# A change to a kernel

A Trainium2 kernel in Tile. Each change is traced through the code before it is run; then its result is given, and at the end why.

## The inputs

From the reference program:

~~~python
D_MODEL = 1024
BATCH = 1
SEQ = 1024
DEPTH = 1
DEC_BATCH = 1
DEC_SEQ = 256
PAST_LEN = 128
D_PLE = 256
D_CONV = D_MODEL // 2
D_RWKV = D_MODEL // 2
HEAD_SIZE = 64
N_HEADS = D_RWKV // HEAD_SIZE
LORA_W = 64
LORA_A = 64
LORA_G = 128
D_FF = 11 * D_MODEL // 4
NORM_EPS = 1e-6
GN_EPS = HEAD_SIZE * 1e-5
IN_SIZES = (D_CONV, D_CONV, D_CONV, D_RWKV, D_RWKV, D_RWKV,
            LORA_W + LORA_A, LORA_W + LORA_A, LORA_G, D_MODEL, D_MODEL)
IN_COLS = sum(IN_SIZES)
kernel_name = 'hybrid_bidir_conv_rwkv7_encoder'
_drawn_inputs = setup_inputs
def setup_inputs(seed: int = 0) -> dict:
    key = jax.random.key(seed)
    ks = iter(jax.random.split(key, 48))
    L = DEPTH
    def nrm(shape, scale):
        return scale * jax.random.normal(next(ks), shape, jnp.float32)
    def gain(shape):
        return 1.0 + nrm(shape, 0.05)
    return {
        'x_prompt': nrm((BATCH, SEQ, D_MODEL), 1.0),
        'x_sample': nrm((DEC_BATCH, DEC_SEQ, D_MODEL), 1.0),
        'p_prompt': nrm((DEPTH, BATCH, SEQ, D_PLE), 1.0),
        'p_sample': nrm((DEPTH, DEC_BATCH, DEC_SEQ, D_PLE), 1.0),
        'norm_mix_pre': gain((L, D_MODEL)),
        'norm_mix_post': gain((L, D_MODEL)),
        'norm_ffn_pre': gain((L, D_MODEL)),
        'norm_ffn_post': gain((L, D_MODEL)),
        'norm_ple_post': gain((L, D_MODEL)),
        'w_in': nrm((L, D_MODEL, IN_COLS), D_MODEL ** -0.5),
        'conv_w': nrm((L, 3, D_CONV), 3 ** -0.5),
        'conv_b': nrm((L, D_CONV), 0.02),
        'w_branch_a': nrm((L, D_CONV, D_MODEL), D_CONV ** -0.5),
        'shift_mu': jax.random.uniform(next(ks), (L, 2, LORA_W + LORA_A), jnp.float32, 0.2, 0.8),
        'decay_w0': -3.0 + nrm((L, 2, D_RWKV), 1.5),
        'decay_w2': nrm((L, 2, LORA_W, D_RWKV), 0.1),
        'iclr_a0': nrm((L, 2, D_RWKV), 0.5),
        'iclr_a2': nrm((L, 2, LORA_A, D_RWKV), LORA_A ** -0.5),
        'gate_g2': nrm((L, LORA_G, D_RWKV), LORA_G ** -0.5),
        'k_k': 0.85 + nrm((L, D_RWKV), 0.05),
        'k_a': 1.0 + nrm((L, D_RWKV), 0.05),
        'r_k': nrm((L, N_HEADS, HEAD_SIZE), 0.1),
        'gn_w': gain((L, D_RWKV)),
        'gn_b': nrm((L, D_RWKV), 0.02),
        'w_branch_b': nrm((L, D_RWKV, D_MODEL), D_RWKV ** -0.5),
        'w_out': nrm((L, D_MODEL, D_MODEL), D_MODEL ** -0.5),
        'w_up': nrm((L, D_MODEL, 2 * D_FF), D_MODEL ** -0.5),
        'ffn_conv_w': nrm((L, 3, 2 * D_FF), 3 ** -0.5),
        'ffn_conv_b': nrm((L, 2 * D_FF), 0.02),
        'w_down': nrm((L, D_FF, D_MODEL), D_FF ** -0.5),
        'w_ple': nrm((L, D_PLE, D_MODEL), D_PLE ** -0.5),
        'w_ple_gate': nrm((L, D_MODEL, D_MODEL), D_MODEL ** -0.5),
    }
def setup_inputs(seed=0):
    import zlib
    import numpy as np
    out = dict(_drawn_inputs(seed))
    spreads = {}
    factors = {'conv_b': 4.466,
     'decay_w2': 3.699,
     'k_k': 3.633,
     'k_a': 3.395,
     'gn_w': 3.322,
     'gn_b': 8.0,
     'ffn_conv_b': 3.845}
    for name, (base, spread) in spreads.items():
        noise = np.random.default_rng([zlib.crc32(name.encode()), seed]).standard_normal(out[name].shape)
        drawn = base * np.exp(spread * noise) if base else spread * noise
        out[name] = __import__('jax').numpy.asarray(drawn.astype(out[name].dtype))
    for name, factor in factors.items():
        out[name] = (out[name] * factor).astype(out[name].dtype)
    return out
~~~

## The kernel

This version passes the check below. Parts that the changes do not touch are left out, as marked.

~~~python
import numpy as np
import concourse.bass as bass
import concourse.tile as tile
from concourse import mybir
F32 = mybir.dt.float32
F32R = mybir.dt.float32r
AF = mybir.ActivationFunctionType
ALU = mybir.AluOpType
PSUM = bass.MemoryType.PSUM
DRAM = bass.MemoryType.DRAM
D = 1024
T = 1280
NT = 10
NCH = 20
DC = 512
FF = 2816
TTS = ((0, 512), (512, 512), (1024, 256))
SEQS = ((0, 1024), (1024, 256))
EXPC = float(np.exp(-0.5))
OFF = dict(hc=0, b=512, c=1024, r=1536, k=2048, v=2560, zf=3072, zb=3200, gd=3328,
           gc=3456, gr=4480)
C_ID = 0
C_MQ = (128, 192)
C_MS = (256, 320)
C_WI = 384
C_IND = C_WI + 256
C_EARLY = C_IND + 2
# ... lines 28 to 30 left out
def constants():
# ... lines 32 to 36 left out
    c[:, C_MQ[0]:C_MQ[0] + 64] = s <= t
    c[:, C_MS[0]:C_MS[0] + 64] = s < t
    c[:, C_MQ[1]:C_MQ[1] + 64] = s >= t
    c[:, C_MS[1]:C_MS[1] + 64] = s > t
    c[:, C_SCAN:C_SCAN + 1300] = (np.arange(1300) % 65 != 0)[None, :]
    wi = np.zeros((128, 8, 32))
    for r in range(4):
        for cc in range(8):
            wi[r * 32:(r + 1) * 32, cc, 4 * cc + r] = 1
    c[:, C_WI:C_WI + 256] = wi.reshape(128, 256)
    for hp in range(4):
        for j in range(2):
            c[2 * hp + j, C_EB + hp * 128 + j * 64:C_EB + hp * 128 + (j + 1) * 64] = 1
# ... lines 50 to 52 left out
class B:
    def __init__(self, tc, I, O):
        self.tc, self.nc, self.I, self.O = tc, tc.nc, I, O
    def sb(self, pool, shape, dt=F32, tag=None, bufs=None):
        kw = {} if bufs is None else dict(bufs=bufs)
        return pool.tile(shape, dt, name=tag, tag=tag, **kw)
    def split(self, x, hi, lo, lo_eng=None):
        nc = self.nc
        nc.scalar.copy(hi, x)
        (lo_eng or nc.vector).tensor_tensor(lo, x, hi.bitcast(F32), ALU.subtract)
    def weight(self, pool, src, tag, bufs, lo_eng=None, raws=2, dma=None):
        nc = self.nc
        K, M = src.shape
        kt = K // 128
        raw = self.sb(pool, [128, kt, M], F32, "raw", raws)
        lo = self.sb(pool, [128, kt, M], F32R, tag + "l", bufs)
        hi = self.sb(pool, [128, kt, M], F32R, tag + "h", bufs)
        (dma or nc.sync).dma_start(raw, src.rearrange("(k p) m -> p k m", p=128))
        self.split(raw, hi, lo, lo_eng)
        return hi, lo
    def mm3(self, out, nk, st, mv, start=True, stop=True):
        nc = self.nc
        for k in range(nk):
            sh, sl = st(k)
            mh, ml = mv(k)
            nc.tensor.matmul(out, sh, mh, start=start and k == 0, stop=False)
            nc.tensor.matmul(out, sh, ml, start=False, stop=False)
            nc.tensor.matmul(out, sl, mh, start=False, stop=stop and k == nk - 1)
    def rsqrt(self, pool, ms, n, tag):
# ... lines 82 to 95 stand in the diff
        ss = self.sb(pool, [128, 1], F32, tag + "ss")
        nc.scalar.activation(junk, x, AF.Square, accum_out=ss)
        ms = self.sb(pool, [128, 1], F32, tag + "ms")
        nc.vector.tensor_scalar(ms, ss, 1.0 / D, 1e-6, ALU.mult, ALU.add)
        return self.rsqrt(pool, ms, 1, tag)
def build(tc, I, O, dbg=None, upto=99):
    b = B(tc, I, O)
    nc = tc.nc
    sb = b.sb
    V, A, G, PE, SP = nc.vector, nc.scalar, nc.gpsimd, nc.tensor, nc.sync
    def tok(name, i, n=1):
        if i < 8:
            return I[name + "_prompt"][0, i * 128:(i + n) * 128, :]
        return I[name + "_sample"][0, (i - 8) * 128:(i - 8 + n) * 128, :]
    def to_in(d, nm, hp, t, w=128):
        SP.dma_start(d_in[d][hp * 128:(hp + 1) * 128, :, IN[nm][0]:IN[nm][1]], t.rearrange("p (g t) -> p g t", t=w))
    def dump(name, ap):
        if dbg is not None and name in dbg:
            SP.dma_start(dbg[name], ap)
    open_pools = {}
    def pool(name, bufs=1, space=None, side=None):
        kw = {}
        if space is not None:
            kw["space"] = space
        if side is not None:
            kw["side"] = side
        cm = tc.tile_pool(name=name, bufs=bufs, **kw)
# ... lines 123 to 125 left out
    def close(*ps):
        for p in ps:
            open_pools.pop(id(p)).__exit__(None, None, None)
# ... lines 129 to 131 left out
    IN = dict(L=(0, 130), kd=(130, 258), nb=(258, 386), kk=(386, 514), r=(514, 642))
    d_v, d_g = dram([2, T, 256], "d_v"), dram([2, T, 256], "d_g")
    d_y = [dram([2, T, 256], f"d_y{d}") for d in range(2)]
    d_ob = dram([T, DC], "d_ob")
    d_yc = dram([DC, T], "d_yc")
    d_th = [dram([D, T], "d_thc"), dram([D, T], "d_thr")]
    d_x1 = dram([T, D], "d_x1")
    cp = pool("cp")
    cst = sb(cp, [128, C_EARLY], F32, "cst")
    SP.dma_start(cst, I["consts"][:, 0:C_EARLY])
    ident = cst[:, C_ID:C_ID + 128]
    ind = cst[:, C_IND:C_IND + 2]
    bon = sb(cp, [128, NT, 8], F32, "bon")
# ... lines 145 to 151 left out
    for i in range(NT):
# ... lines 153 to 155 left out
        rs = b.rms(p0, x, xs, "n0")
        V.scalar_tensor_tensor(xs, x, rs, gmix, ALU.mult, ALU.mult)
        for j in range(2):
            ps = sb(pt, [128, 4, 128], F32, "tp", 2)
# ... lines 160 to 168 left out
    PC, at = {}, 0
# ... lines 170 to 176 left out
    ps = sb(pt, [128, 4, 128], F32, "tp", 2)
    PE.transpose(ps[:, 0, 0:at], prow[0:at, :], ident[0:at, 0:at])
    V.tensor_copy(pcol[:, 0:at], ps[:, 0, 0:at])
    pc = lambda name, i: pcol[:, PC[name] + i:PC[name] + i + 1]
# ... lines 181 to 184 left out
    wp = pool("wp", 1, side="right")
    p1 = pool("p1", 1, side="right")
    def w_in(off, m=128):
        return I["w_in"][0, :, off:off + m]
    def block_cm(src, nbuf=2):
        hi, lo = b.weight(wp, src, "w", nbuf)
        ps = sb(pm, [128, 3 * 512], F32, "mm")
# ... lines 192 to 198 left out
    for d in range(2):
        lo = sb(p1, [128, DC], F32R, f"lwl{d}")
        hi = sb(p1, [128, DC], F32R, f"lwh{d}")
        raw = sb(p1, [128, DC], F32, "t2", 1)
# ... lines 203 to 208 left out
    for d in range(2):
        ps = block_cm(w_in(OFF["zf" if d == 0 else "zb"]))
# ... lines 211 to 216 left out
        for (s0, n), po in zip(SEQS, PADO):
            A.copy(z[:, po:po + n], ps[:, s0:s0 + n])
            sh = po - 1 if d == 0 else po + 1
# ... lines 220 to 226 left out
    psn = sb(pt, [128, NT, 8], F32, "tp", 2)
    for hp in range(4):
        ps = block_cm(w_in(OFF["k"] + hp * 128))
        k = sb(p1, [128, T], F32, f"k{hp}")
        A.copy(k, ps[:, 0:T])
        kk = sb(p1, [128, T], F32, f"kk{hp}")
# ... lines 233 to 242 left out
    psr = sb(pm, [128, 3 * 512], F32, "mm")
# ... lines 244 to 248 left out
    for hp in range(4):
        ps = sb(pm, [128, 3 * 512], F32, "mm")
# ... lines 251 to 255 left out
    psn = sb(pt, [128, NT, 8], F32, "tp", 2)
    for hp in range(4):
        ps = block_cm(w_in(OFF["r"] + hp * 128))
# ... lines 259 to 267 left out
    for d in range(2):
        for hp in range(4):
            hs = slice(hp * 128, (hp + 1) * 128)
            for which in range(2):
                rows = slice(64 * which, 64 * which + 64)
                ps = sb(pm, [128, 3 * 512], F32, "mm")
# ... lines 274 to 276 left out
                if which == 0:
                    L = sb(p1, [128, NCH, 65], F32, "o5", 4)
                    lo = 1 if d == 0 else 0
                    z0 = 0 if d == 0 else 64
                    V.memset(L[:, :, z0:z0 + 1], 0.0)
                    A.activation(L[:, :, lo:lo + 64], ps[:, 0:T].rearrange("p (c t) -> p c t", t=64), AF.Tanh,
                                 bias=half[:, 4 * d + hp:4 * d + hp + 1], scale=0.5)
                    V.tensor_scalar(L[:, :, lo:lo + 64], L[:, :, lo:lo + 64], 1.0, None, ALU.add)
                    Lf = L.rearrange("p c t -> p (c t)")
                    Lv = Lf if d == 0 else Lf[:, ::-1]
                    V.tensor_tensor_scan(Lv, scan_mask, Lv, 0.0, ALU.mult, ALU.add)
                    to_in(d, "L", hp, Lf, 130)
                else:
                    a = sb(p1, [128, T], F32, "o5", 4)
                    A.activation(a, ps[:, 0:T], AF.Tanh, bias=half[:, 8 + 4 * d + hp:8 + 4 * d + hp + 1], scale=0.5)
                    kd = sb(p1, [128, T], F32, "o5", 4)
                    V.tensor_scalar(kd, a, half[:, 16 + hp:17 + hp], half[:, 20 + hp:21 + hp], ALU.mult, ALU.add)
                    V.tensor_tensor(kd, kd, ks[hp], ALU.mult)
                    to_in(d, "kd", hp, kd)
                    V.tensor_scalar(a, a, -0.5, -0.5, ALU.mult, ALU.add)
                    V.tensor_tensor(a, a, kks[hp], ALU.mult)
                    to_in(d, "nb", hp, a)
    ps = block_cm(w_in(OFF["gd"]))
    gl = sb(p1, [128, T], F32R, "zl0")
    gh = sb(p1, [128, T], F32R, "zh0")
    g32 = sb(p1, [128, T], F32, "o5", 4)
    A.activation(g32, ps[:, 0:T], AF.Tanh, scale=0.5)
    V.tensor_scalar(g32, g32, 0.5, 0.5, ALU.mult, ALU.add)
    b.split(g32, gh, gl)
    g2l = sb(p1, [128, DC], F32R, "lwl0")
    g2h = sb(p1, [128, DC], F32R, "lwh0")
    raw = sb(p1, [128, DC], F32, "t2", 1)
    for par in range(2):
        SP.dma_start(raw[:, par * 256:(par + 1) * 256].rearrange("p (h v) -> p h v", v=64),
                     I["gate_g2"][0].rearrange("k (h p v) -> p k h v", p=2, v=64)[par])
    b.split(raw, g2h, g2l)
    for i in range(NT):
        tk = slice(i * 128, (i + 1) * 128)
        ps = sb(pt, [128, DC], F32, "tp", 2)
        b.mm3(ps, 1, lambda k: (gh[:, tk], gl[:, tk]), lambda k: (g2h, g2l))
        gt = sb(p1, [128, DC], F32, "o5", 4)
        A.copy(gt, ps)
        SP.dma_start(d_g[:, tk, :].rearrange("q t m -> t q m"), gt.rearrange("t (q m) -> t q m", q=2))
    close(p1, wp, pm, pt)
    pmm = pool("pmm", 2, PSUM)
    pg = pool("pg", 2, PSUM)
# ... lines 323 to 344 stand in the diff
                self.begin()
            for (t0, n), po in zip(TTS, PADS):
                ps = sb(pmm, [128, 512], F32, "mm")[:, 0:n]
                for k in range(8):
                    mm3(ps, (hi[:, k, :], lo[:, k, :]), ucm(t0, n)(k), k, 7)
# ... lines 350 to 370 stand in the diff
                for j in range(2):
                    tk = slice((2 * i2 + j) * 128, (2 * i2 + j + 1) * 128)
                    for k in range(8):
                        hi, lo = self.w[k // 4]
                        mm3(ps[:, j, :], (U[:, k, 0, tk], U[:, k, 1, tk]), (hi[:, k % 4, :], lo[:, k % 4, :]), k, 7)
                        yield 0.33
                vt = sb(wk, [128, 2, 256], F32, "gth", 2)
                A.copy(vt, ps)
                A.dma_start(d_v[self.par, i2 * 256:(i2 + 1) * 256, :].rearrange("(j p) m -> p j m", p=128), vt)
    def conv(i):
        def begin_hc():
            cv["p"] = sb(wk, [128, 1284], F32, "cvp", 1)
            for c in (0, 1025, 1026, 1283):
                G.memset(cv["p"][:, c:c + 1], 0.0)
# ... lines 385 to 398 stand in the diff
                Block(OFF["b"] + i * 128, ev_b, begin_b)]
    def gate(which, j):
        def ev(ps, t0, n, po):
            t = sb(wk, [128, 512], F32, "gth", 2)
# ... lines 403 to 501 stand in the diff
        S = st[n]
        Ut = sb(wk, [128, 32, 32], F32, "U", 1)
        for r in range(4):
            SP.dma_start(Ut[r * 32:(r + 1) * 32], S["dA"])
        W = S["W"] = sb(wk, [128, 8, 32], F32, "W", 1)
        G.tensor_copy(W, cst[:, C_WI:C_WI + 256].rearrange("p (c j) -> p c j", c=8))
        for i in (range(31) if d == 0 else range(31, 0, -1)):
            cs = slice(0, i // 4 + 1) if d == 0 else slice(i // 4, 8)
            js = slice(i + 1, 32) if d == 0 else slice(0, i)
            nc_, nj = cs.stop - cs.start, js.stop - js.start
            tm = sb(wk, [128, 8, 32], F32, "tm", 1)
            G.tensor_tensor(tm[:, cs, js], W[:, cs, i:i + 1].broadcast_to((128, nc_, nj)),
                            Ut[:, i:i + 1, js].broadcast_to((128, nc_, nj)), ALU.mult)
            G.tensor_tensor(W[:, cs, js], W[:, cs, js], tm[:, cs, js], ALU.add)
    def quads(d):
        b1, b2 = (0, 1) if d == 0 else (1, 0)
        c1, c2 = slice(b1 * 32, b1 * 32 + 32), slice(b2 * 32, b2 * 32 + 32)
        r1 = [slice(par * 64 + b1 * 32, par * 64 + b1 * 32 + 32) for par in range(2)]
        r2 = [slice(par * 64 + b2 * 32, par * 64 + b2 * 32 + 32) for par in range(2)]
        return c1, c2, r1, r2
    def b_back(n):
        d, g = steps[n]
        S = st[n]
        Mt, W = MT[n % 2], S["W"]
        c1, c2, r1, r2 = quads(d)
        dW = dr.tile([32, 32, 32], F32, name="dW", tag="dW", bufs=2)
        for r in range(4):
            SP.dma_start(dW.rearrange("u (c r) j -> r u c j", r=4)[r], W[r * 32:(r + 1) * 32])
# ... lines 530 to 542 stand in the diff
        c1, c2, r1, r2 = quads(d)
        ps = sb(pa, [128, 8, 32], F32, "x")
# ... lines 545 to 551 stand in the diff
        d, g = steps[n]
        S, Mt = st[n], MT[n % 2]
        c1, c2, r1, r2 = quads(d)
# ... lines 555 to 561 stand in the diff
        return (0, 1) if steps[n][0] == 0 else (1, 0)
# ... lines 563 to 645 stand in the diff
    items = [VBlock(0), VBlock(1)]
    for i in range(4):
        items += conv(i)
# ... lines 649 to 739 stand in the diff
        return
    pt = pool("pt3", 2, PSUM)
    pm = pool("pm3", 2, PSUM)
    ab = pool("ab", 1, side="left")
    gp = pool("gp", 1, side="right")
    wp = pool("wp3", 1, side="right")
    p3 = pool("p3", 1, side="right")
    ych, ycl = sb(ab, [128, 4, T], F32R, "ych"), sb(ab, [128, 4, T], F32R, "ycl")
    obh, obl = sb(ab, [128, 4, T], F32R, "obh"), sb(ab, [128, 4, T], F32R, "obl")
    for i in range(4):
        yc = sb(p3, [128, T], F32, "th", 4)
        SP.dma_start(yc, d_yc[i * 128:(i + 1) * 128, :])
        b.split(yc, ych[:, i, :], ycl[:, i, :])
    for i in range(NT):
        tk = slice(i * 128, (i + 1) * 128)
        o = sb(p3, [128, DC], F32, "ob", 3)
        SP.dma_start(o, d_ob[tk, :])
        ps = sb(pt, [128, 4, 128], F32, "tp")
        for k in range(4):
            PE.transpose(ps[:, k, :], o[:, k * 128:(k + 1) * 128], ident)
        A.copy(obh[:, :, tk], ps)
        V.tensor_tensor(obl[:, :, tk], ps, obh[:, :, tk].bitcast(F32), ALU.subtract)
    MG = [sb(gp, [128, 8, 2, n], F32R, f"MG{q}") for q, (t0, n) in enumerate(TTS)]
    for j in range(8):
        js = slice(j * 128, (j + 1) * 128)
        pss, ths = [], []
        for which, (wn, xh, xl) in enumerate((("w_branch_a", ych, ycl), ("w_branch_b", obh, obl))):
            hi, lo = b.weight(wp, I[wn][0, :, js], "w", 3, raws=3)
            th = sb(p3, [128, T], F32, "th", 4)
            SP.dma_start(th, d_th[which][js, :])
            ps = sb(pm, [128, 3 * 512], F32, "mm")
            for t0, n in TTS:
                b.mm3(ps[:, t0:t0 + n], 4, lambda k: (hi[:, k, :], lo[:, k, :]),
                      lambda k: (xh[:, k, t0:t0 + n], xl[:, k, t0:t0 + n]))
            V.scalar_tensor_tensor(th, th, 1.0, ps[:, 0:T], ALU.add, ALU.mult)
            ths.append(th)
        V.tensor_tensor(ths[0], ths[0], ths[1], ALU.add)
        for q, (t0, n) in enumerate(TTS):
            A.mul(MG[q][:, j, 0, :], ths[0][:, t0:t0 + n], 0.5)
            V.scalar_tensor_tensor(MG[q][:, j, 1, :], ths[0][:, t0:t0 + n], 0.5, MG[q][:, j, 0, :].bitcast(F32), ALU.mult, ALU.subtract)
    close(p3, wp, ab)
    wo = pool("wo", 1, side="left")
    p4 = pool("p4", 1, side="right")
    gpost, gffn = sb(p4, [128, D], F32, "gpost"), sb(p4, [128, D], F32, "gffn")
    SP.dma_start(gpost, I["norm_mix_post"].broadcast_to((128, D)))
    SP.dma_start(gffn, I["norm_ffn_pre"].broadcast_to((128, D)))
    wos = []
    for k in range(8):
        lo, hi = sb(wo, [128, D], F32R, f"wol{k}"), sb(wo, [128, D], F32R, f"woh{k}")
        raw = sb(p4, [128, D], F32, "raw", 3)
# ... lines 790 to 793 left out
    def to_u2(q):
# ... lines 795 to 797 left out
        for i in range(t0 // 128, (t0 + n) // 128):
            tk = slice(i * 128 - t0, (i + 1) * 128 - t0)
            for j in range(2):
                ps = sb(pt, [128, 4, 128], F32, "tp")
# ... lines 802 to 806 left out
    for i in range(NT):
        q = 0 if i < 4 else 1 if i < 8 else 2
        tk = slice(i * 128 - TTS[q][0], (i + 1) * 128 - TTS[q][0])
        x = sb(p4, [128, D], F32, "x", 2)
        SP.dma_start(x, tok("x", i))
        ps = sb(pm, [128, 3 * 512], F32, "mm")
# ... lines 813 to 817 left out
        rs = b.rms(p4, ps[:, 0:D], xs, "n1")
# ... lines 819 to 821 left out
        rs = b.rms(p4, x, xs, "n2")
# ... lines 823 to 837 left out
    ps = sb(pd, [128, 512], F32, "dn")
# ... lines 839 to 842 left out
    def up_block(cb):
        hi, lo = b.weight(p5, I["w_up"][0, :, cb * 128:(cb + 1) * 128], "w", 2, G, 4)
        ps = sb(pm, [128, 3 * 512], F32, "mm")
# ... lines 846 to 855 left out
    for q0 in range(0, NK, 2):
        acts, wds = [], []
        for kb in (q0, q0 + 1):
# ... lines 859 to 866 left out
            lo, hi = sb(p5, [128, D], F32R, "wdl", 2), sb(p5, [128, D], F32R, "wdh", 2)
            raw = sb(p5, [128, D], F32, "raw", 4)
# ... lines 869 to 871 left out
        for i in range(NT):
            tk = slice(i * 128, (i + 1) * 128)
# ... lines 874 to 891 left out
    for k in range(2):
        raw = sb(p6, [128, D], F32, "raw", 3)
# ... lines 894 to 896 left out
    for h in range(2):
        w = sb(gp, [128, 8, 2, 512], F32R, f"MG{h}")
        for k in range(0, 8, 2):
            raw = sb(p6, [128, D], F32, "raw", 3).rearrange("p (k m) -> p k m", k=2)
# ... lines 901 to 903 left out
    for i in range(NT):
        tk = slice(i * 128, (i + 1) * 128)
# ... lines 906 to 911 left out
        ps = sb(pt, [128, 4, 128], F32, "tp")
# ... lines 913 to 917 left out
        rs = b.rms(p6, f[:, i, :], t, "n3")
# ... lines 919 to 922 left out
            ps = sb(pt, [128, 4, 128], F32, "tp")
# ... lines 924 to 930 left out
            pl = sb(pm, [128, 512], F32, "mm")
            b.mm3(pl, 2, lambda k: (pT[:, k, 0, :], pT[:, k, 1, :]), lambda k: (wph[:, k, hs], wpl[:, k, hs]))
            ps = sb(pm, [128, 512], F32, "mm")
# ... lines 934 to 937 left out
        rs = b.rms(p6, t, f[:, i, :], "n4")
# ... lines 939 to 950 left out
def kernel(**inputs):
# ... lines 952 to 954 left out
    arrays, I, O = {}, {}, {}
    for name in _INS:
        a = np.ascontiguousarray(inputs[name])
        arrays[f"in_{name}"] = a
        I[name] = nc.dram_tensor(f"in_{name}", a.shape, mybir.dt.from_np(a.dtype), kind="ExternalInput").ap()
    c = constants()
    arrays["in_consts"] = c
    I["consts"] = nc.dram_tensor("in_consts", c.shape, F32, kind="ExternalInput").ap()
    for name, shape in _OUTS:
        O[name] = nc.dram_tensor(f"out_{name}", shape, F32, kind="ExternalOutput").ap()
# ... lines 965 to 968 left out
~~~

## The check

Each version is built for the chip and then run in the instruction-level simulator with its race detector on. The run must end, and the outputs must be finite and agree with the reference within bounds. A version can fail by a data race, a semaphore race, a deadlock, NaN or inf, wrong values, a read of memory that it has not written, or a refusal by the build. The simulator fills memory that was never written with NaN and refuses most reads of bytes that still belong to an earlier tile. Tile gives a tile its slot at its first write; tiles of one tag take their slots in the order in which the code first writes them, while other ready work may be reordered; a deadlock over slots is found when the kernel is built. The race detector takes semaphore waits and drains, with what follows from them, as order. Queue order serves between TensorE's matmuls and transposes, except in the row-tile case below; on another engine it does not order a compute instruction's write after an earlier compute instruction's read, whatever the distance. It also counts as data races, when nothing orders them, two engines on one PSUM bank and 32-partition quadrant, reads included; two matmuls from different row tiles of one tiling mode into one bank and quadrant; and two Pool instructions in which different Q7 cores both read or both write the same 16 partitions, the cores being counted from each operand's start partition. A wait on an engine's compute instruction covers its earlier compute instructions. Most reads of SBUF or PSUM bytes last written under another tensor's name are refused, padding included.

## Change 1, to the kernel above

~~~diff
--- before.py
+++ after.py
@@ -82,14 +82,16 @@
         nc = self.nc
         s = self.sb(pool, [128, n], F32, tag + "s")
         nc.scalar.activation(s, ms, AF.Sqrt)
+        return self.newton(pool, ms, s, n, tag, nc.vector)
+    def newton(self, pool, ms, s, n, tag, V):
         r = self.sb(pool, [128, n], F32, tag + "r")
-        nc.vector.reciprocal(r, s)
+        V.reciprocal(r, s)
         q = self.sb(pool, [128, n], F32, tag + "q")
-        nc.vector.tensor_tensor(q, r, r, ALU.mult)
-        nc.vector.tensor_tensor(q, q, ms, ALU.mult)
-        nc.vector.tensor_scalar(q, q, -0.5, 1.5, ALU.mult, ALU.add)
+        V.tensor_tensor(q, r, r, ALU.mult)
+        V.tensor_tensor(q, q, ms, ALU.mult)
+        V.tensor_scalar(q, q, -0.5, 1.5, ALU.mult, ALU.add)
         o = self.sb(pool, [128, n], F32, tag + "o")
-        nc.vector.tensor_tensor(o, r, q, ALU.mult)
+        V.tensor_tensor(o, r, q, ALU.mult)
         return o
     def rms(self, pool, x, junk, tag):
         nc = self.nc
@@ -323,22 +325,33 @@
     pa = pool("pa", 1, PSUM)
     wp = pool("wp2", 1, side="right")
     wk = pool("wk", 1, side="right")
-    def mm(*a, **k):
-        tc.keep_in_program_order(PE.matmul(*a, **k))
-    def tp(*a, **k):
-        tc.keep_in_program_order(PE.transpose(*a, **k))
+    class Pin:
+        def __init__(self, e):
+            self.e = e
+        def __getattr__(self, nm):
+            f = getattr(self.e, nm)
+            return lambda *a, **k: tc.keep_in_program_order(f(*a, **k))
+    PE0, V0, A0, G0, SP0 = PE, V, A, G, SP
+    PE, V, A, G, SP = (Pin(e) for e in (PE, V, A, G, SP))
     def mm3(out, st_, mv, k, last):
         (sh, sl), (mh, ml) = st_, mv
-        mm(out, sh, mh, start=k == 0, stop=False)
-        mm(out, sh, ml, start=False, stop=False)
-        mm(out, sl, mh, start=False, stop=k == last)
+        PE.matmul(out, sh, mh, start=k == 0, stop=False)
+        PE.matmul(out, sh, ml, start=False, stop=False)
+        PE.matmul(out, sl, mh, start=False, stop=k == last)
     PADS = (1, 513, 1027)
     cv = {}
     class Block:
+        parts, us = 1, 13.0
         def __init__(self, off, evac, begin=None):
             self.off, self.evac, self.begin = off, evac, begin
-        def load(self):
-            self.w = b.weight(wp, w_in(self.off), "w", 2, dma=A)
+        def load(self, _):
+            self.raw = sb(wp, [128, 8, 128], F32, "raw", 2)
+            A.dma_start(self.raw, w_in(self.off).rearrange("(k p) m -> p k m", p=128))
+        def split(self, _):
+            self.w = sb(wp, [128, 8, 128], F32R, "wh", 2), sb(wp, [128, 8, 128], F32R, "wl", 2)
+            A.copy(self.w[0], self.raw)
+            yield
+            V.tensor_tensor(self.w[1], self.raw, self.w[0].bitcast(F32), ALU.subtract)
         def units(self):
             hi, lo = self.w
             if self.begin:
@@ -350,21 +363,24 @@
                     yield n / 512 * 0.65
                 self.evac(ps, t0, n, po)
     class VBlock:
+        parts, us = 2, 26.0
         def __init__(self, par):
-            self.par = par
-        def load(self):
+            self.par, self.raw, self.w = par, [], []
+        def load(self, kb):
             src = I["w_in"][0, :, OFF["v"]:OFF["v"] + DC].rearrange("(k p) (h q v) -> q k p h v", p=128, q=2, v=64)[self.par]
-            self.w = []
-            for kb in range(2):
-                raw = sb(wp, [128, 4, 256], F32, "raw", 2)
-                if kb == 0:
-                    lo, hi = sb(wp, [128, 4, 256], F32R, "wl", 2), sb(wp, [128, 4, 256], F32R, "wh", 2)
-                else:
-                    lo, hi = sb(wk, [128, 4, 256], F32R, "cvp", 1), sb(wk, [128, 4, 256], F32R, "cvy", 1)
-                for k in range(4):
-                    SP.dma_start(raw[:, k, :].rearrange("p (h v) -> p h v", v=64), src[kb * 4 + k])
-                b.split(raw, hi, lo)
-                self.w.append((hi, lo))
+            raw = sb(wp, [128, 4, 256], F32, "raw", 2)
+            for k in range(4):
+                SP.dma_start(raw[:, k, :].rearrange("p (h v) -> p h v", v=64), src[kb * 4 + k])
+            self.raw.append(raw)
+        def split(self, kb):
+            if kb == 0:
+                hi, lo = sb(wp, [128, 4, 256], F32R, "wh", 2), sb(wp, [128, 4, 256], F32R, "wl", 2)
+            else:
+                hi, lo = sb(wk, [128, 4, 256], F32R, "cvy", 1), sb(wk, [128, 4, 256], F32R, "cvp", 1)
+            A.copy(hi, self.raw[kb])
+            yield
+            V.tensor_tensor(lo, self.raw[kb], hi.bitcast(F32), ALU.subtract)
+            self.w.append((hi, lo))
         def units(self):
             for i2 in range(5):
                 ps = sb(pmm, [128, 2, 256], F32, "mm")
@@ -385,14 +401,15 @@
         def begin_b():
             p = cv["p"]
             y = cv["y"] = sb(wk, [128, 1284], F32, "cvy", 1)
-            V.tensor_scalar(y[:, 1:1283], p[:, 1:1283], pc("conv_w", 4 + i), pc("conv_b", i), ALU.mult, ALU.add)
-            V.scalar_tensor_tensor(y[:, 1:1283], p[:, 0:1282], pc("conv_w", i), y[:, 1:1283], ALU.mult, ALU.add)
-            V.scalar_tensor_tensor(y[:, 1:1283], p[:, 2:1284], pc("conv_w", 8 + i), y[:, 1:1283], ALU.mult, ALU.add)
+            side([lambda: V.tensor_scalar(y[:, 1:1283], p[:, 1:1283], pc("conv_w", 4 + i), pc("conv_b", i), ALU.mult, ALU.add),
+                  lambda: V.scalar_tensor_tensor(y[:, 1:1283], p[:, 0:1282], pc("conv_w", i), y[:, 1:1283], ALU.mult, ALU.add),
+                  lambda: V.scalar_tensor_tensor(y[:, 1:1283], p[:, 2:1284], pc("conv_w", 8 + i), y[:, 1:1283], ALU.mult, ALU.add)])
         def ev_hc(ps, t0, n, po):
             A.copy(cv["p"][:, po:po + n], ps)
         def ev_c(ps, t0, n, po):
             V.tensor_tensor(cv["p"][:, po:po + n], ps, cv["p"][:, po:po + n], ALU.mult)
         def ev_b(ps, t0, n, po):
+            run_side()
             V.tensor_tensor(cv["y"][:, po:po + n], ps, cv["y"][:, po:po + n], ALU.mult)
             SP.dma_start(d_yc[i * 128:(i + 1) * 128, t0:t0 + n], cv["y"][:, po:po + n])
         return [Block(OFF["hc"] + i * 128, ev_hc, begin_hc), Block(OFF["c"] + i * 128, ev_c),
@@ -403,99 +420,128 @@
             A.activation(t[:, 0:n], ps, AF.Tanh, scale=0.5)
             A.dma_start(d_th[which][j * 128:(j + 1) * 128, t0:t0 + n], t[:, 0:n])
         return Block(OFF["gc" if which == 0 else "gr"] + j * 128, ev)
+    sides = []
+    def side(fs):
+        sides.extend(fs)
+    def run_side(n=1000):
+        for _ in range(min(n, len(sides))):
+            sides.pop(0)()
     class Fill:
         def __init__(self, items):
             self.items, self.at, self.cur, self.debt = items, 0, None, 0.0
-            self.left = sum(26.0 if isinstance(x, VBlock) else 13.0 for x in items)
-            items[0].load()
+            self.left = sum(x.us for x in items)
+            self.q = [(x, p) for x in items for p in range(x.parts)]
+            self.nl = self.ns = 0
+        def load_next(self):
+            if self.nl < len(self.q):
+                x, p = self.q[self.nl]
+                x.load(p)
+                self.nl += 1
+        def split_next(self):
+            if self.ns < len(self.q):
+                x, p = self.q[self.ns]
+                yield from x.split(p)
+                self.ns += 1
+                self.load_next()
         def run(self, us):
             self.debt += us
+            since = 0.0
             while self.debt > 0:
                 if self.cur is None:
                     if self.at == len(self.items):
                         self.debt = 0.0
+                        run_side()
                         return
-                    self.cur = self.items[self.at].units()
+                    x = self.items[self.at]
+                    self.cur = x.units()
                     self.at += 1
-                    if self.at < len(self.items):
-                        self.items[self.at].load()
+                    nxt = self.items[self.at].parts if self.at < len(self.items) else 0
+                    self.todo = [self.split_next() for _ in range(nxt)]
+                    self.n = 0
                 t = next(self.cur, None)
                 if t is None:
                     self.cur = None
                     continue
+                self.n += 1
+                if self.n >= 4 and self.n % 4 == 0 and self.todo:
+                    if next(self.todo[0], self) is self:
+                        self.todo.pop(0)
                 self.debt -= t
                 self.left -= t
-    LS = [sb(wk, [128, 2, 8, 128], F32, f"LS{i}") for i in range(3)]
-    ZL = [sb(wk, [128, 2, 8, 128], F32, f"ZL{i}") for i in range(2)]
+                since += t
+                if since > 0.9:
+                    run_side(1)
+                    since = 0.0
+    LS = [sb(wk, [128, 3, 8, 64], F32, f"LS{i}") for i in range(3)]
+    ZL = [sb(wk, [128, 2, 8, 128], F32, f"ZL{i}") for i in range(3)]
     MT = [sb(wk, [128, 8, 64], F32, f"MT{i}") for i in range(2)]
-    for i in range(3):
-        for par in range(2):
-            vr, qo = slice((1 - par) * 64, (2 - par) * 64), (1 - par) * 64
-            G.memset(LS[i][vr, par, :, qo:qo + 64], 0.0)
     steps = [(0, g) for g in range(10)] + [(1, g) for g in (7, 6, 5, 4, 3, 2, 1, 0, 9, 8)]
+    N = len(steps)
     st = {}
     vv = lambda t, g, par: t[par, g * 128:(g + 1) * 128, :].rearrange("(c t) m -> t c m", c=2)
     u4 = lambda t: t.rearrange("p (h c) t -> p h c t", c=2)
     halves = [slice(0, 64), slice(64, 128)]
     def load_x(n):
+        if n >= N:
+            return
         d, g = steps[n]
         st[n] = dict(X=sb(wk, [128, 4, 642], F32, "X", 1))
         SP.dma_start(st[n]["X"], d_in[d][:, g, :].rearrange("(h p) x -> p h x", p=128))
     def load_v(n):
+        if n >= N:
+            return
         d, g = steps[n]
         SV = st[n]["SV"] = sb(wk, [128, 2, 2, 4, 64], F32, "SV", 2)
         for par in range(2):
             SP.dma_start(SV[halves[1 - par], :, par].rearrange("t c h v -> t c (h v)"), vv(d_v, g, par))
-    def a1_prep(n):
+    def a_prep(n):
+        if n >= N:
+            return []
         d, g = steps[n]
         S = st[n]
         ld = {nm: S["X"][:, :, lo:hi].rearrange("p h (c t) -> p h c t", c=2) for nm, (lo, hi) in IN.items()}
         inc, prv = (slice(1, 65), slice(0, 64)) if d == 0 else (slice(0, 64), slice(1, 65))
-        P = S["P"] = sb(wk, [128, 8, 65], F32, "P", 2)
+        P = S["P"] = sb(wk, [128, 8, 65], F32, "P", 3)
         Pi = sb(wk, [128, 8, 64], F32, "Pi", 1)
-        A.activation(u4(Pi), ld["L"][:, :, :, inc], AF.Exp, scale=EXPC / 2)
-        A.activation(u4(P), ld["L"], AF.Exp, scale=-EXPC / 2)
-        K = S["K"] = sb(wk, [128, 8, 192], F32, "K", 1)
+        K = S["K"] = sb(wk, [128, 8, 128], F32, "K", 1)
         L = LS[n % 3]
-        for par in range(2):
-            rw, co = halves[par], par * 64
-            V.tensor_tensor(u4(K[rw, :, 128 * par:128 * par + 64]), ld["nb"][rw], u4(Pi[rw]), ALU.mult)
-            V.tensor_tensor(u4(L[rw, par, :, co:co + 64]), ld["kk"][rw], u4(P[rw, :, prv]), ALU.mult)
-        V.tensor_tensor(u4(K[:, :, 64:128]), ld["kd"], u4(Pi), ALU.mult)
-        for par in range(2):
-            rw, qo = halves[par], (1 - par) * 64
-            V.tensor_tensor(u4(L[rw, par, :, qo:qo + 64]), ld["r"][rw], u4(P[rw, :, inc]), ALU.mult)
         S["AT"] = sb(wk, [128, 8, 64], F32, "AT", 2)
         S["dA"] = dr.tile([32, 32, 32], F32, name="dA", tag="dA", bufs=2)
-    def a1_gram(n, par):
+        fs = [lambda: A.activation(u4(Pi), ld["L"][:, :, :, inc], AF.Exp, scale=EXPC / 2),
+              lambda: A.activation(u4(P), ld["L"], AF.Exp, scale=-EXPC / 2)]
+        for par in range(2):
+            rw, co, qo = halves[par], par * 64, (1 - par) * 64
+            fs += [lambda rw=rw, co=co: V.tensor_tensor(u4(K[rw, :, co:co + 64]), ld["nb"][rw], u4(Pi[rw]), ALU.mult),
+                   lambda rw=rw, qo=qo: V.tensor_tensor(u4(K[rw, :, qo:qo + 64]), ld["kd"][rw], u4(Pi[rw]), ALU.mult),
+                   lambda rw=rw, par=par: V.tensor_tensor(u4(L[rw, par]), ld["kk"][rw], u4(P[rw, :, prv]), ALU.mult)]
+        fs.append(lambda: V.tensor_tensor(u4(L[:, 2]), ld["r"], u4(P[:, :, inc]), ALU.mult))
+        fs.append(lambda: load_x(n + 1))
+        return fs
+    def a_gram(n, par, h):
         d, g = steps[n]
         S = st[n]
-        K, L, AT, dA = S["K"], LS[n % 3], S["AT"], S["dA"]
-        MS = cst[:, C_MS[d]:C_MS[d] + 64].unsqueeze(1).broadcast_to((128, 8, 64))
-        rw, ow, co = halves[par], halves[1 - par], par * 64
-        ps = sb(pg, [128, 8, 64], F32, "g")
-        for u in range(8):
-            mm(ps[:, u, :], K[rw, u, co:co + 128], L[rw, par, u, co:co + 64], start=True, stop=True)
-        V.tensor_tensor(AT[rw], ps[rw], MS[rw], ALU.mult)
-        for h in range(2):
-            q = par * 2 + h
-            SP.dma_start(dA[q * 8:q * 8 + 8].rearrange("u s t -> s u t"), AT[q * 32:q * 32 + 32, :, h * 32:h * 32 + 32])
-        V.tensor_tensor(L[ow, par, :, co:co + 64], ps[ow], MS[ow], ALU.mult)
-    def a2_q(n, par):
-        d, g = steps[n]
-        K, L, Zl = st[n]["K"], LS[n % 3], ZL[n % 2]
-        MQ = cst[:, C_MQ[d]:C_MQ[d] + 64].unsqueeze(1).broadcast_to((128, 8, 64))
-        rw, co, qo = halves[par], par * 64, (1 - par) * 64
-        ps = sb(pg, [128, 8, 64], F32, "g")
-        for u in range(8):
-            mm(ps[:, u, :], K[rw, u, co:co + 128], L[rw, par, u, qo:qo + 64], start=True, stop=True)
-        V.tensor_tensor(Zl[:, par, :, qo:qo + 64], ps, MQ, ALU.mult)
-    def a2_t(n, par):
-        K, Zl = st[n]["K"], ZL[n % 2]
+        K, L, Zl, AT = S["K"], LS[n % 3], ZL[n % 3], S["AT"]
+        bc = lambda c: cst[:, c:c + 64].unsqueeze(1).broadcast_to((128, 4, 64))
+        MS, MQ = bc(C_MS[d]), bc(C_MQ[d])
+        rw, ow, co, qo = halves[par], halves[1 - par], par * 64, (1 - par) * 64
+        ps = sb(pg, [128, 4, 128], F32, "g")
+        us = slice(4 * h, 4 * h + 4)
+        for u in range(4):
+            PE.matmul(ps[:, u, :], K[rw, 4 * h + u, :], L[rw, par::2 - par, 4 * h + u, :], start=True, stop=True)
+        cc, qc = slice(0, 64), slice(64, 128)
+        V.tensor_tensor(AT[rw, us], ps[rw, :, cc], MS[rw], ALU.mult)
+        V.tensor_tensor(L[ow, par, us], ps[ow, :, cc], MS[ow], ALU.mult)
+        V.tensor_tensor(Zl[:, par, us, qo:qo + 64], ps[:, :, qc], MQ, ALU.mult)
+        if h == 1:
+            for hh in range(2):
+                q = par * 2 + hh
+                SP.dma_start(S["dA"][q * 8:q * 8 + 8].rearrange("u s t -> s u t"), AT[q * 32:q * 32 + 32, :, hh * 32:hh * 32 + 32])
+    def a_t(n, par):
+        K, Zl = st[n]["K"], ZL[n % 3]
         rw, co = halves[par], par * 64
         ps = sb(pg, [128, 8, 64], F32, "g")
         for u in range(8):
-            tp(ps[:, u, :], K[rw, u, co:co + 128], ident[rw, rw])
+            PE.transpose(ps[:, u, :], K[rw, u, :], ident[rw, rw])
         A.copy(Zl[:, par, :, co:co + 64], ps)
     def b_inv(n):
         d, g = steps[n]
@@ -530,13 +576,16 @@
         if n in (0, 1, 10, 11):
             for par in range(2):
                 V.memset(Mt[r2[par], :, c1], 0.0)
-        Dm = S["D"] = sb(wk, [128, 8, 32], F32, "Dm", 1)
         for par in range(2):
             for h in range(2):
                 q = par * 2 + h
                 SP.dma_start(Mt[q * 32:q * 32 + 32, :, h * 32:h * 32 + 32], dW[q * 8:q * 8 + 8].rearrange("u s j -> s u j"))
-        for par in range(2):
-            V.transpose(Dm[r1[par]], Mt[r1[par], :, c1])
+    def b_d(n):
+        d, g = steps[n]
+        c1, c2, r1, r2 = quads(d)
+        Dm = st[n]["D"] = sb(wk, [128, 8, 32], F32, "Dm", 1)
+        for par in range(2):
+            V.transpose(Dm[r1[par]], MT[n % 2][r1[par], :, c1])
     def b_x2(n):
         d, g = steps[n]
         S = st[n]
@@ -545,7 +594,7 @@
         X2 = S["X2"] = sb(wk, [128, 8, 32], F32, "X2", 1)
         for par in range(2):
             for u in range(8):
-                mm(ps[r2[par], u, :], S["AT"][r1[par], u, c2], S["D"][r1[par], u, :], start=True, stop=True)
+                PE.matmul(ps[r2[par], u, :], S["AT"][r1[par], u, c2], S["D"][r1[par], u, :], start=True, stop=True)
         for par in range(2):
             A.copy(X2[r2[par]], ps[r2[par]])
     def b_m21(n):
@@ -555,7 +604,7 @@
         ps = sb(pa, [128, 8, 32], F32, "x")
         for par in range(2):
             for u in range(8):
-                mm(ps[r1[par], u, :], S["X2"][r2[par], u, :], Mt[r2[par], u, c2], start=True, stop=True)
+                PE.matmul(ps[r1[par], u, :], S["X2"][r2[par], u, :], Mt[r2[par], u, c2], start=True, stop=True)
         for par in range(2):
             A.copy(Mt[r1[par], :, c2], ps[r1[par]])
     def chunks(n):
@@ -563,83 +612,106 @@
     def c_p1(n, ci):
         S, c = st[n], chunks(n)[ci]
         SV, L = S["SV"], LS[n % 3]
-        if ci == 0:
-            S["Y"] = sb(wk, [128, 2, 4, 64], F32, "Y", 1)
-            if n in (0, 8, 10, 18):
-                for par in range(2):
-                    V.memset(SV[halves[par], c, par], 0.0)
-        ps1 = S["ps1"] = sb(pa, [128, 2, 4, 64], F32, "p1")
-        for par in range(2):
+        if ci == 0 and n in (0, 8, 10, 18):
+            for par in range(2):
+                V.memset(SV[halves[par], c, par], 0.0)
+        ps1 = sb(pa, [128, 4, 64], F32, "p1")
+        for par in range(2):
+            rw, co = halves[par], par * 64
             for hp in range(4):
-                mm(ps1[:, par, hp, :], L[:, par, 2 * hp + c, :], SV[:, c, par, hp, :], start=True, stop=True)
+                PE.matmul(ps1[rw, hp, :], L[:, par, 2 * hp + c, :], SV[:, c, par, hp, :], start=True, stop=True)
         R = S["R"] = sb(wk, [128, 4, 64], F32, "R", 1)
-        A.copy(R[0:64], ps1[0:64, 0])
-        V.tensor_copy(R[64:128], ps1[64:128, 1])
+        A.copy(R[0:64], ps1[0:64])
+        V.tensor_copy(R[64:128], ps1[64:128])
+        psy = S["psy"] = sb(pa, [128, 4, 64], F32, "y")
+        for par in range(2):
+            rw, ow, qo = halves[par], halves[1 - par], (1 - par) * 64
+            for hp in range(4):
+                PE.matmul(psy[ow, hp, :], L[rw, 2, 2 * hp + c, :], SV[rw, c, par, hp, :], start=hp == 0, stop=False, skip_group_check=True)
         Sc = S["Sc"] = sb(wk, [128, 4, 64], F32, "Sc", 2)
         for par in range(2):
             A.copy(Sc[halves[par]], SV[halves[par], c, par])
     def c_sa(n, ci):
         S, c = st[n], chunks(n)[ci]
         SV, Mt = S["SV"], MT[n % 2]
-        ps2 = sb(pa, [128, 4, 64], F32, "s")
+        ps2 = sb(pa, [128, 4, 64], F32, "p1")
         for par in range(2):
             rw = halves[par]
             for hp in range(4):
-                mm(ps2[rw, hp, :], Mt[rw, 2 * hp + c, :], S["R"][rw, hp, :], start=True, stop=True)
+                PE.matmul(ps2[rw, hp, :], Mt[rw, 2 * hp + c, :], S["R"][rw, hp, :], start=True, stop=True)
         A.copy(SV[0:64, c, 0], ps2[0:64])
         V.tensor_copy(SV[64:128, c, 1], ps2[64:128])
     def c_z(n, ci):
         d, g = steps[n]
         S, order = st[n], chunks(n)
         c = order[ci]
-        P, SV, Zl, Sc, Y, ps1 = u4(S["P"]), S["SV"], ZL[n % 2], S["Sc"], S["Y"], S["ps1"]
+        P, SV, Zl, Sc, psy = u4(S["P"]), S["SV"], ZL[n % 3], S["Sc"], S["psy"]
         pcx = 64 if d == 0 else 0
-        ps3 = sb(pa, [128, 2, 4, 64], F32, "p3")
-        for par in range(2):
-            for hp in range(4):
-                mm(ps3[:, par, hp, :], Zl[:, par, 2 * hp + c, :], SV[:, c, par, hp, :], start=True, stop=True)
         if not (ci == 1 and n in (7, 9, 17, 19)):
+            ps3 = sb(pa, [128, 4, 64], F32, "p3")
             nSV, nc_ = (SV, order[1]) if ci == 0 else (st[n + 1]["SV"], chunks(n + 1)[0])
             for par in range(2):
+                rw, co = halves[par], par * 64
+                for hp in range(4):
+                    PE.matmul(ps3[rw, hp, :], Zl[:, par, 2 * hp + c, co:co + 64], SV[:, c, par, hp, :], start=True, stop=True)
+            V.tensor_tensor(Sc, ps3, Sc, ALU.add)
+            for par in range(2):
                 rw = halves[par]
-                V.tensor_tensor(Sc[rw], ps3[rw, par], Sc[rw], ALU.add)
                 V.tensor_tensor(nSV[rw, nc_, par], Sc[rw], P[rw, :, c, pcx:pcx + 1].broadcast_to((64, 4, 64)), ALU.mult)
         for par in range(2):
-            yr = halves[1 - par]
-            yq = sb(wk, [128, 4, 64], F32, "yq", 1)
-            A.copy(yq[yr], ps1[yr, par])
-            V.tensor_tensor(Y[yr, c], ps3[yr, par], yq[yr], ALU.add)
+            ow, qo = halves[1 - par], (1 - par) * 64
+            for hp in range(4):
+                PE.matmul(psy[ow, hp, :], Zl[:, par, 2 * hp + c, qo:qo + 64], SV[:, c, par, hp, :], start=False, stop=hp == 3, skip_group_check=True)
+        if ci == 0:
+            S["Y"] = sb(wk, [128, 2, 4, 64], F32, "Y", 2)
+        A.copy(S["Y"][:, c], psy)
         if ci == 1:
             for par in range(2):
-                SP.dma_start(vv(d_y[d], g, par), Y[halves[1 - par]].rearrange("t c h v -> t c (h v)"))
+                SP.dma_start(vv(d_y[d], g, par), S["Y"][halves[1 - par]].rearrange("t c h v -> t c (h v)"))
     gnw, gnb = sb(wk, [128, DC], F32, "gnw"), sb(wk, [128, DC], F32, "gnb")
     for t, nm in ((gnw, "gn_w"), (gnb, "gn_b")):
         for par in range(2):
             SP.dma_start(t[:, par * 256:(par + 1) * 256].rearrange("p (h v) -> p h v", v=64),
                          I[nm][0].rearrange("(h p v) -> p h v", p=2, v=64)[par].unsqueeze(0).broadcast_to((128, 4, 64)))
-    def group_norm(g):
+    def gn_load(g):
         tk = slice(g * 128, (g + 1) * 128)
         ya, yb = sb(wk, [128, 2, DC], F32, "cvp", 1), sb(wk, [128, 2, DC], F32, "cvy", 1)
-        y, y2, v, q = ya[:, 0], ya[:, 1], yb[:, 0], yb[:, 1]
-        for t, src in ((y, d_y[0]), (y2, d_y[1]), (v, d_v), (q, d_g)):
+        t4 = ya[:, 0], ya[:, 1], yb[:, 0], yb[:, 1]
+        for t, src in zip(t4, (d_y[0], d_y[1], d_v, d_g)):
             SP.dma_start(t.rearrange("t (q m) -> t q m", q=2), src[:, tk, :].rearrange("q t m -> t q m"))
+        return t4
+    def group_norm(g, t4):
+        tk = slice(g * 128, (g + 1) * 128)
+        y, y2, v, q = t4
         h8 = lambda t: t.rearrange("p (h v) -> p h v", v=64)
         bc = lambda t: t.unsqueeze(2).broadcast_to((128, 8, 64))
         V.tensor_tensor(y, y, y2, ALU.add)
+        yield
         mean = sb(wk, [128, 8], F32, "gm", 2)
         V.tensor_reduce(mean, h8(y), mybir.AxisListType.X, ALU.add)
         V.tensor_scalar(mean, mean, 1.0 / 64, None, ALU.mult)
+        yield
         V.tensor_tensor(h8(y), h8(y), bc(mean), ALU.subtract)
         A.activation(y2, y, AF.Square)
+        yield
+        yield
         var = sb(wk, [128, 8], F32, "gv", 2)
         V.tensor_reduce(var, h8(y2), mybir.AxisListType.X, ALU.add)
         V.tensor_scalar(var, var, 1.0 / 64, 64e-5, ALU.mult, ALU.add)
-        rs = b.rsqrt(wk, var, 8, "gr")
+        s = sb(wk, [128, 8], F32, "grs")
+        A.activation(s, var, AF.Sqrt)
+        V.tensor_tensor(h8(v), h8(v), bc(bon[:, g, :]), ALU.mult)
+        yield
+        rs = b.newton(wk, var, s, 8, "gr", V)
+        yield
         V.tensor_tensor(h8(y), h8(y), bc(rs), ALU.mult)
+        yield
         V.tensor_tensor(y, y, gnw, ALU.mult)
+        yield
         V.tensor_tensor(y, y, gnb, ALU.add)
-        V.tensor_tensor(h8(v), h8(v), bc(bon[:, g, :]), ALU.mult)
+        yield
         V.tensor_tensor(y, y, v, ALU.add)
+        yield
         pq = lambda t: t.rearrange("t (p h v) -> t p h v", p=2, v=64)
         V.tensor_tensor(y2.rearrange("t (h p v) -> t p h v", p=2, v=64), pq(y), pq(q), ALU.mult)
         SP.dma_start(d_ob[tk, :], y2)
@@ -649,91 +721,114 @@
     for j in range(8):
         items += [gate(0, j), gate(1, j)]
     fill = Fill(items)
-    N = len(steps)
+    go = lambda us: fill.run(us)
     load_x(0)
-    a1_prep(0)
-    load_x(1)
-    fill.run(4.0)
+    fill.load_next()
+    fill.load_next()
+    for f in a_prep(0):
+        f()
+    for _ in range(2):
+        for _ in fill.split_next():
+            pass
     for par in range(2):
-        a1_gram(0, par)
-        fill.run(1.0)
+        for h in range(2):
+            a_gram(0, par, h)
+            go(0.6)
     b_inv(0)
     for par in range(2):
-        a2_q(0, par)
-        fill.run(1.0)
-        a2_t(0, par)
-        fill.run(1.0)
-    a1_prep(1)
-    load_x(2)
-    fill.run(10.0)
+        a_t(0, par)
+        go(0.6)
+    side(a_prep(1))
+    go(11.0)
+    run_side()
     for par in range(2):
-        a1_gram(1, par)
-        fill.run(1.0)
+        for h in range(2):
+            a_gram(1, par, h)
+            go(0.6)
+    for par in range(2):
+        a_t(1, par)
+        go(0.6)
+    go(8.0)
+    b_back(0)
     b_inv(1)
-    b_back(0)
-    fill.run(16.0)
+    side(a_prep(2))
+    go(10.0)
+    b_d(0)
     b_x2(0)
-    fill.run(2.0)
+    go(2.0)
     b_m21(0)
     while fill.at < 3:
-        fill.run(1.0)
+        go(1.0)
     load_v(0)
     load_v(1)
-    fill.run(4.0)
+    run_side()
+    go(4.0)
+    gn = iter(())
+    def gap(us):
+        k = max(1, round(us / 0.8))
+        for _ in range(k):
+            fill.run(us * share / k)
+            next(gn, None)
     for n in range(N):
-        share = fill.left / (N - n) / 19.2
-        def gap(x):
-            fill.run(x * share)
+        share = fill.left / (N - n) / 19.0
         nx, nx2 = n + 1 < N, n + 2 < N
+        if n >= 12:
+            gn = group_norm(gl_g, gl_t)
         c_p1(n, 0)
-        gap(1.0)
-        if nx:
-            a2_q(n + 1, 0)
-        gap(1.0)
+        gap(1.5)
         c_sa(n, 0)
-        gap(1.0)
-        if nx:
-            a2_t(n + 1, 0)
-        gap(1.0)
+        gap(1.5)
         c_z(n, 0)
-        gap(1.2)
-        if nx:
-            a2_q(n + 1, 1)
-        gap(1.2)
-        c_p1(n, 1)
-        gap(1.0)
-        if nx:
-            a2_t(n + 1, 1)
-        if nx2:
-            a1_prep(n + 2)
-        if n + 3 < N:
-            load_x(n + 3)
-        gap(1.0)
-        c_sa(n, 1)
-        gap(2.0)
-        c_z(n, 1)
-        gap(2.0)
-        if nx2:
-            a1_gram(n + 2, 0)
-        gap(1.5)
-        if nx2:
-            a1_gram(n + 2, 1)
         if nx:
             b_back(n + 1)
+        gap(1.0)
+        if nx2:
+            a_gram(n + 2, 0, 0)
+        gap(0.8)
+        if nx2:
+            a_gram(n + 2, 0, 1)
+        gap(0.8)
+        if nx2:
+            a_gram(n + 2, 1, 0)
+        gap(0.8)
+        if nx2:
+            a_gram(n + 2, 1, 1)
+        c_p1(n, 1)
+        side(a_prep(n + 3))
+        gap(1.5)
+        c_sa(n, 1)
+        gap(1.5)
+        c_z(n, 1)
         if nx2:
             b_inv(n + 2)
             load_v(n + 2)
+        gap(1.0)
+        if nx2:
+            a_t(n + 2, 0)
+            gap(0.8)
+            a_t(n + 2, 1)
+        if nx:
+            b_d(n + 1)
         gap(2.0)
         if nx:
             b_x2(n + 1)
         gap(2.0)
         if nx:
             b_m21(n + 1)
-        gap(1.3)
+        gap(2.8)
+        run_side()
+        for _ in gn:
+            pass
         if n >= 11:
-            group_norm(steps[n - 1][1])
+            gl_g = steps[n][1] if n < 0 else steps[n - 1][1]
+            gl_t = gn_load(gl_g)
     fill.run(1000.0)
-    group_norm(steps[N - 1][1])
+    for g_ in (gl_g, steps[N - 1][1]):
+        if g_ != gl_g:
+            gl_t = gn_load(g_)
+        for _ in group_norm(g_, gl_t):
+            pass
+    PE, V, A, G, SP = PE0, V0, A0, G0, SP0
     close(wk, wp, pa, pg, pmm, up)
     if upto == 2:
         close(cp, dr)
~~~

### Trace

1. Hunks in order.
- `newton` is split out of `rsqrt`, with its engine passed in.
- `Pin` wraps PE, V, A, G and SP, so every call goes through `tc.keep_in_program_order`; before, only PE work did.
- `Block`/`VBlock`: load and split become parts (tags raw, wh, wl, cvp, cvy).
- conv: `begin_b` queues its three V ops on `sides`; `ev_b` calls `run_side()`.
- `Fill`: queue of loads and splits, one side per 0.9 us of fill.
- LS becomes [128,3,8,64], ZL has 3 tiles, P has 3 bufs, K is [128,8,128] with 1 buf, Y has 2 bufs.
- `a_prep` returns lambdas; `a_gram` merges the gram products; `a_t` transposes.
- `b_d` is split off; `c_p1`, `c_sa`, `c_z` use banks p1, y, p3.
- `group_norm` becomes a generator; the main loop is reordered.

2. Gram operands. `L[rw, par::2 - par, 4*h+u, :]` picks planes 0,2 for par 0 and 1,2 for par 1, which is kk then r: 128 moving columns. K has nb at `co` and kd at `qo`, so `ps[rw]` holds the nb rows and `ps[ow]` the kd rows. These match the reads into AT, L and Zl. The tile is 4*128*4 = 2048 bytes, one bank. The two `par` values use different tiles, so the two row tiles do not share a bank while both tiles are live.

3. PSUM budget: pmm 2, pg 2, pa tags x, p1, y, p3 = 4. The sum is 8 banks, which fits.

4. Does psy accumulate properly? In `c_p1`, `start=hp == 0` clears the bits of the bank in the two quadrants of `ow`. hp 1..3 find clear bits and overwrite, as the Trainium skill's PSUM page describes. `c_z` then adds with start=False. The par 0 matmul uses rows 0-63 into partitions 64-127; par 1 uses rows 64-127 into 0-63. Different row tiles thus reach different quadrants. psy is read only after the last `c_z` matmul. No fault.

5. State path. `ps3[rw]` comes from Zl columns `co:co+64`, which `a_t` fills from ps. `Sc + ps3` covers all 128 rows. SV(n+2) is loaded after `c_z(n,1)`, so two bufs suffice. LS[n%3] is rewritten by `a_prep(n+3)`, queued after `c_p1(n,1)`, its last reader. ZL[(n+2)%3] differs from n%3 and (n+1)%3.

6. Lifetimes of P. `a_prep(n+3)` writes P(n+3) with 3 bufs. `c_z(n,1)` still reads P(n): `V.tensor_tensor(nSV[rw, nc_, par], Sc[rw], P[rw, :, c, pcx:pcx + 1]...`. P(n+1) and P(n+2) are alive too. The `side(a_prep(n + 3))` call stands after `c_p1(n,1)` and before `c_z(n,1)`. Question: can the P(n+3) write, with its readers, be issued before `c_z(n,1)`? Previously V and A were free to be reordered around such a wait; now each engine is pinned.

7. How fast do sides run one at a time? Between `side` and `c_z(n,1)` lie two `gap(1.5)`, about 2.9 us of fill. Each run is about 0.72 us, with `since` reset per run and units of 0.65, so a side runs only where two units fall in one run: roughly two sides. The list starts Pi, P, nb, kd, then `L[rw, par]`, so this path does not reach the L write before `c_z`. But `ev_b` calls `run_side()` with n=1000 and drains all of it.

8. When does `ev_b` fall? A Block has 8 units each of 0.65, 0.65, 0.325; its evacuations come at 5.2, 10.4 and 13.0 us. Before the loop the grants are 3.6+11+3.6+8+10+2 = 38.2, then steps of 1.0 to 53.2 (VBlocks take 160*0.33 = 52.8), then 4.0: 57.2. Counted from the first Block, the grant is 4.4. `left` is 416-57.35 = 358.65. The gaps of one trip sum to 18.0, with share = left/(N-n)/19. `side` is at 6.4, `c_sa(n,1)` at 7.9, `c_z(n,1)` at 9.4 shares.

9. Grants at trip starts: n=0 4.40 (share 0.944), n=1 21.39 (0.947), n=2 38.43 (0.949), n=3 55.51 (0.951), n=4 72.63 (0.955), n=5 89.83 (0.959), n=6 107.08 (0.962).
The b blocks start at 26, 65, 104, 143, so the `ev_b` calls fall at 31.2, 36.4, 39; 70.2, 75.4, 78; 109.2, 114.4, 117; and so on.
Windows from `side` to `c_z(n,1)`: n=1 27.45-30.29 (31.2 is later); n=3 61.6-64.5 (70.2 later); n=4 78.75-81.6 (78 earlier); n=6 113.24-116.13. The call at 114.4 lies inside, with over 1 us of margin on both sides, before `c_sa(6,1)` at 114.68.

10. Trip n=6 followed. 6 is not in (7, 9, 17, 19), so `c_z(6,1)` does read P(6). At 114.4, `run_side()` emits all of what remains of `a_prep(9)`, before `c_sa(6,1)` and `c_z(6,1)`.
- The A write of P(9) needs a slot; P(6), P(7), P(8) hold all three, so it waits for P(6)'s last read, the V multiply of `c_z(6,1)`.
- The V write `L[rw, par]` reads P(9), so it waits for that A write.
- The V multiply of `c_z(6,1)` comes later on V, and pinning keeps it behind the L write.
This is a closed circle.

11. The same event closes a second circle through K (1 buf). K(9)'s V write waits for `a_t(8)`, which reads K(8) and is issued after `c_z(6,1)` on PE. The `c_z` matmul needs SV from `c_sa`'s `V.tensor_copy`, which stands behind the K(9) write on V. Either circle alone suffices.

12. Is X safe? `load_x(n+1)` is the last lambda of the list, after all readers of X(n): safe. In `group_norm`, cvp/cvy are taken from n=11 on, after the convs end near 156 us, so they do not meet.

13. Space: ZL +8 KiB, P +2, Y +2, against LS -6, K -2, yq -1. Growth is about 3 KiB; the total cannot be formed from the printed lines. The body of `keep_in_program_order` is not shown; its name and its former use for PE say that the order of issue is held.

14. Forecast: the numeric path traces cleanly. The weak place is the three P slots and one K slot under fully pinned queues, with `ev_b` draining `sides` between `c_p1(6,1)` and `c_sa(6,1)`. That closes a slot circle on a fixed schedule, which should be met as the kernel is built, ahead of any run-time fault. A pass would require the pinning to be looser than its name.

Verdict before the run: it deadlocks (chance of passing: 22 in 100).

### Result

The version deadlocked.

~~~text
DeadlockException: Deadlock detected!
Tile cvy_2183 (needed by I-2185, InstTensorCopy from kernel.py::333) is waiting for a slot of tag 'cvy' (without tag= or offset=, a tile's tag is its name) of pool 'wk' (bufs=1); all of that tag's slots are held by cvy_1970.
Tile mm_2263 (needed by I-2264, InstMatmult from kernel.py::333) is waiting for a slot of tag 'mm' (without tag= or offset=, a tile's tag is its name) of pool 'pmm' (bufs=2); all of that tag's slots are held by mm_1987, mm_2205.
Tile X_2293 (needed by I-2294, InstDMACopy from kernel.py::333) is waiting for a slot of tag 'X' (without tag= or offset=, a tile's tag is its name) of pool 'wk' (bufs=1); all of that tag's slots are held by X_1959.
Tile W_2492 (needed by I-2493, InstTensorCopy from kernel.py::333) is waiting for a slot of tag 'W' (without tag= or offset=, a tile's tag is its name) of pool 'wk' (bufs=1); all of that tag's slots are held by W_2051.
If the tiles on a line above must be live at the same time, raise bufs= for their tag or give some of them another tag.
  line 1060, in kernel: with tile.TileContext(nc) as tc:
~~~

## Trying a fix

The message's first line is `VBlock.split(1)`: the `A.copy` I-2185 wants cvy_2183 for `VBlock(1)`, while cvy_1970 holds `VBlock(0)`'s second weight half. `Fill.run` emits that copy at unit 12. `VBlock(0)` reads cvy_1970 until unit 80 and first calls `A.copy(vt, ps)` after unit 16. Pinned A therefore cannot evacuate mm_1987; mm_2205 fills, mm_2263 waits, and PE never ends `VBlock(0)`. The early split with pinned A set this off. `VBlock(0)` needs other storage: the two SV slots have the same size and are idle until `load_v(0)`. The same slip stands at `side(a_prep(n + 3))`: steps 10 and 11 show the P and K circles when `ev_b` drains it. Queuing it after `a_t(n + 2, 1)` puts every old reader first.

~~~diff
--- before.py
+++ after.py
@@ -376,4 +376,6 @@
             if kb == 0:
                 hi, lo = sb(wp, [128, 4, 256], F32R, "wh", 2), sb(wp, [128, 4, 256], F32R, "wl", 2)
+            elif self.par == 0:
+                hi, lo = sb(wk, [128, 4, 256], F32R, "SV", 2), sb(wk, [128, 4, 256], F32R, "SV", 2)
             else:
                 hi, lo = sb(wk, [128, 4, 256], F32R, "cvy", 1), sb(wk, [128, 4, 256], F32R, "cvp", 1)
@@ -795,5 +797,4 @@
             a_gram(n + 2, 1, 1)
         c_p1(n, 1)
-        side(a_prep(n + 3))
         gap(1.5)
         c_sa(n, 1)
@@ -808,4 +809,5 @@
             gap(0.8)
             a_t(n + 2, 1)
+        side(a_prep(n + 3))
         if nx:
             b_d(n + 1)
~~~

`VBlock(1)` now finds cvy and cvp free, and `load_v(0)` follows all reads of `VBlock(0)`'s SV tiles. P, K and LS are rewritten only after their earlier readers in code order, so a drain by `ev_b` is harmless. SV tiles are 4096 bytes either way, so the patch adds no space. The total after the change remains unknown, and a race or a numeric fault beyond the deadlock could still appear, but the printed paths trace cleanly. Chance of passing: 77 in 100.

The patched version passed the check.

The run confirms that the patched version builds and agrees with the reference in the simulator; it was not run on a chip. The SV tiles cure the reported circle and keep the early split. The move of `side(a_prep(n + 3))` was not tested alone, so it is not proven to be needed. It gives up the overlap of that preparation with `c_sa(n, 1)` and `c_z(n, 1)`: 6.8 shares remain of 11.6.

## Why change 1 failed

The rule is in the message: a tile waits until its tag has a free slot. The code adds that `Pin` keeps A in program order. A write that waits for a slot must therefore not stand ahead of an instruction on its own engine that the slot's last reader needs. Before the change only PE was pinned, so the evacuations on A could overtake an early split.

On a chip. The build stops while the instructions are being ordered, so no program exists and nothing reaches a chip.

The trace in hindsight. Right outcome, wrong cause. Step 14 decided it, calling "the three P slots and one K slot" the weak place. The message names neither: it names `cvy`, among others, which the code places before the main loop. Step 12 looked at cvp/cvy only for `group_norm` against the convs; the VBlock splits were listed in step 1 and never run by hand. The "roughly two sides" of step 7 is too many: with units of 0.65 and about 0.72 us granted per run, two units fall in one run at most about once in the four runs of that window, though its conclusion about the L write stands.

The recounts hold: 38.2 us before the `fill.at` loop, 53.2 at its end, 57.2 after the `go(4.0)` that follows, 18.0 per trip, `ev_b` at 114.4 between 113.24 and 114.68. So the circles of steps 10 and 11 look sound, but no run shows them. The patched version lacks both, since `side(a_prep(n + 3))` now follows `c_z(n, 1)` and `a_t(n + 2, 1)`. No run had that line in its old place with the first circle gone, so the results leave those circles open.

To carry over. When a change pins an engine's program order, check each prefetch whose tag has no free slot at that point, whatever its number of slots: if a reader that must finish before the slot is freed depends on a later instruction of that same engine, such as a PSUM evacuation, the order closes a circle. Run the prologue's first trips before the steady loop.
